# Double-buffered pair tiles and a new placement of the background steps of the gated delta rule among the projection units

A Trainium2 kernel in Tile, reviewed for correctness before it was run.

## The reference

~~~python
import jax, jax.numpy as jnp
from jax import lax
import numpy as np
D_MODEL = 1024
BATCH = 1
SEQ = 2048
DEPTH = 1
DEC_BATCH = 8
DEC_SEQ = 16
PAST_LEN = 128
CHUNK = 64
GDN_HEADS = 4
GDN_HEAD_DIM = 128
GDN_WIDTH = GDN_HEADS * GDN_HEAD_DIM
SC_WIDTH = D_MODEL - GDN_WIDTH
GDN_CONV = 4
SC_CONV = 3
D_FF = -(-8 * D_MODEL // (3 * 256)) * 256
EPS = 1e-6
OFF_QKV = 3 * GDN_WIDTH
OFF_Z = OFF_QKV + GDN_WIDTH
OFF_B = OFF_Z + GDN_HEADS
OFF_A = OFF_B + GDN_HEADS
OFF_SB = OFF_A + SC_WIDTH
OFF_SC = OFF_SB + SC_WIDTH
IN_DIM = OFF_SC + SC_WIDTH
kernel_name = 'hybrid_gdn_shortconv_stream_step'
def rmsnorm(x, g):
    xf = x.astype(jnp.float32)
    y = xf * lax.rsqrt(jnp.mean(xf * xf, axis=-1, keepdims=True) + EPS)
    return (y * g.astype(jnp.float32)).astype(x.dtype)
def l2norm(x):
    return x * lax.rsqrt(jnp.sum(x * x, axis=-1, keepdims=True) + EPS)
def causal_dwconv(x, prev, w):
    width = w.shape[0]
    L = x.shape[1]
    xp = jnp.concatenate([prev.astype(x.dtype), x], axis=1)
    y = xp[:, 0:L] * w[0]
    for i in range(1, width):
        y = y + xp[:, i:i + L] * w[i]
    return y, xp[:, xp.shape[1] - (width - 1):]
def gated_delta_rule(q, k, v, g, beta, S0, chunk):
    B, L, H, DK = q.shape
    DV = v.shape[-1]
    N = L // chunk
    def blk(t):
        return jnp.moveaxis(t.reshape((B, N, chunk, H) + t.shape[3:]), 3, 2)
    q, k, v, beta = blk(q), blk(k), blk(v), blk(beta)
    g = jnp.cumsum(blk(g), axis=-1)
    idx = jnp.arange(chunk)
    causal = idx[:, None] >= idx[None, :]
    strict = idx[:, None] > idx[None, :]
    decay = jnp.exp(jnp.where(causal, g[..., :, None] - g[..., None, :], -jnp.inf))
    kb = k * beta[..., None]
    A = jnp.where(strict, jnp.einsum('bnhid,bnhjd->bnhij', kb, k) * decay, 0.0)
    eye = jnp.eye(chunk, dtype=jnp.float32)
    rhs = jnp.concatenate([v * beta[..., None], kb * jnp.exp(g)[..., None]], axis=-1)
    sol = lax.linalg.triangular_solve(eye + A, rhs, left_side=True, lower=True, unit_diagonal=True)
    u, w = sol[..., :DV], sol[..., DV:]
    qk = jnp.einsum('bnhid,bnhjd->bnhij', q, k) * decay
    qg = q * jnp.exp(g)[..., None]
    g_last = g[..., -1]
    k_tail = k * jnp.exp(g_last[..., None] - g)[..., None]
    a_last = jnp.exp(g_last)
    def step(S, xs):
        qg_c, qk_c, u_c, w_c, kt_c, al_c = xs
        v_new = u_c - jnp.einsum('bhcd,bhde->bhce', w_c, S)
        o = jnp.einsum('bhcd,bhde->bhce', qg_c, S) + jnp.einsum('bhij,bhje->bhie', qk_c, v_new)
        S = S * al_c[..., None, None] + jnp.einsum('bhcd,bhce->bhde', kt_c, v_new)
        return S, o
    xs = tuple(jnp.moveaxis(t, 1, 0) for t in (qg, qk, u, w, k_tail, a_last))
    S, o = lax.scan(step, S0.astype(jnp.float32), xs)
    o = o.transpose(1, 0, 3, 2, 4).reshape(B, L, H, DV)
    return o, S
def hybrid_layer(x, conv_prev, S0, sc_prev, norm_mix_pre, w_in, conv_qkv_w, a_log, dt_bias,
                 gdn_norm_w, conv_sc_w, w_o, norm_mix_post, norm_ffn_pre, w_gate, w_up, w_down,
                 norm_ffn_post):
    B, L, _ = x.shape
    chunk = min(CHUNK, L)
    h = rmsnorm(x, norm_mix_pre)
    P = h @ w_in
    qkv_in = P[..., :OFF_QKV]
    z = P[..., OFF_QKV:OFF_Z]
    b_raw = P[..., OFF_Z:OFF_B].astype(jnp.float32)
    a_raw = P[..., OFF_B:OFF_A].astype(jnp.float32)
    sc_b = P[..., OFF_A:OFF_SB]
    sc_c = P[..., OFF_SB:OFF_SC]
    sc_h = P[..., OFF_SC:]
    qkv, conv_new = causal_dwconv(qkv_in, conv_prev, conv_qkv_w)
    qkv = jax.nn.silu(qkv.astype(jnp.float32))
    q = l2norm(qkv[..., :GDN_WIDTH].reshape(B, L, GDN_HEADS, GDN_HEAD_DIM)) * (GDN_HEAD_DIM ** -0.5)
    k = l2norm(qkv[..., GDN_WIDTH:2 * GDN_WIDTH].reshape(B, L, GDN_HEADS, GDN_HEAD_DIM))
    v = qkv[..., 2 * GDN_WIDTH:].reshape(B, L, GDN_HEADS, GDN_HEAD_DIM)
    beta = jax.nn.sigmoid(b_raw)
    g = -jnp.exp(a_log.astype(jnp.float32)) * jax.nn.softplus(a_raw + dt_bias.astype(jnp.float32))
    o, S_new = gated_delta_rule(q, k, v, g, beta, S0, chunk)
    zf = z.astype(jnp.float32).reshape(B, L, GDN_HEADS, GDN_HEAD_DIM)
    o = (rmsnorm(o, gdn_norm_w) * jax.nn.silu(zf)).reshape(B, L, GDN_WIDTH).astype(x.dtype)
    sc_y, sc_new = causal_dwconv(sc_c * sc_h, sc_prev, conv_sc_w)
    sc_out = sc_b * sc_y
    mix = jnp.concatenate([o, sc_out.astype(x.dtype)], axis=-1) @ w_o
    x = x + rmsnorm(mix, norm_mix_post)
    h = rmsnorm(x, norm_ffn_pre)
    f = (jax.nn.silu(h @ w_gate) * (h @ w_up)) @ w_down
    x = x + rmsnorm(f, norm_ffn_post)
    return x, conv_new, S_new, sc_new
def setup_inputs(seed: int = 0) -> dict:
    key = jax.random.key(seed)
    ks = jax.random.split(key, 24)
    f32 = jnp.float32
    def nrm(k, shape, scale):
        return jax.random.normal(k, shape, f32) * scale
    def gain(k, shape):
        return 1.0 + 0.02 * jax.random.normal(k, shape, f32)
    dt = jnp.exp(jax.random.uniform(ks[9], (DEPTH, GDN_HEADS), f32, np.log(1e-3), np.log(1e-1)))
    return {
        'x_prompt': nrm(ks[0], (BATCH, SEQ, D_MODEL), 1.0),
        'x_sample': nrm(ks[1], (DEC_BATCH, DEC_SEQ, D_MODEL), 1.0),
        'cache_gdn_conv': nrm(ks[2], (DEPTH, DEC_BATCH, GDN_CONV - 1, 3 * GDN_WIDTH), 1.0),
        'state_gdn': nrm(ks[3], (DEPTH, DEC_BATCH, GDN_HEADS, GDN_HEAD_DIM, GDN_HEAD_DIM), 0.05),
        'cache_sc_conv': nrm(ks[4], (DEPTH, DEC_BATCH, SC_CONV - 1, SC_WIDTH), 1.0),
        'norm_mix_pre': gain(ks[5], (DEPTH, D_MODEL)),
        'w_in': nrm(ks[6], (DEPTH, D_MODEL, IN_DIM), D_MODEL ** -0.5),
        'conv_qkv_w': nrm(ks[7], (DEPTH, GDN_CONV, 3 * GDN_WIDTH), GDN_CONV ** -0.5),
        'a_log': jnp.log(jax.random.uniform(ks[8], (DEPTH, GDN_HEADS), f32, 1.0, 16.0)),
        'dt_bias': dt + jnp.log(-jnp.expm1(-dt)),
        'gdn_norm_w': gain(ks[10], (DEPTH, GDN_HEAD_DIM)),
        'conv_sc_w': nrm(ks[11], (DEPTH, SC_CONV, SC_WIDTH), SC_CONV ** -0.5),
        'w_o': nrm(ks[12], (DEPTH, D_MODEL, D_MODEL), D_MODEL ** -0.5),
        'norm_mix_post': gain(ks[13], (DEPTH, D_MODEL)),
        'norm_ffn_pre': gain(ks[14], (DEPTH, D_MODEL)),
        'w_gate': nrm(ks[15], (DEPTH, D_MODEL, D_FF), D_MODEL ** -0.5),
        'w_up': nrm(ks[16], (DEPTH, D_MODEL, D_FF), D_MODEL ** -0.5),
        'w_down': nrm(ks[17], (DEPTH, D_FF, D_MODEL), D_FF ** -0.5),
        'norm_ffn_post': gain(ks[18], (DEPTH, D_MODEL)),
    }
def reference(x_prompt, x_sample, cache_gdn_conv, state_gdn, cache_sc_conv, norm_mix_pre, w_in,
              conv_qkv_w, a_log, dt_bias, gdn_norm_w, conv_sc_w, w_o, norm_mix_post, norm_ffn_pre,
              w_gate, w_up, w_down, norm_ffn_post):
    params = (norm_mix_pre, w_in, conv_qkv_w, a_log, dt_bias, gdn_norm_w, conv_sc_w, w_o,
              norm_mix_post, norm_ffn_pre, w_gate, w_up, w_down, norm_ffn_post)
    def run(x, conv0, s0, sc0):
        convs, states, scs = [], [], []
        for l in range(DEPTH):
            x, c, s, sc = hybrid_layer(x, conv0[l], s0[l], sc0[l], *[p[l] for p in params])
            convs.append(c)
            states.append(s)
            scs.append(sc)
        return x, jnp.stack(convs), jnp.stack(states), jnp.stack(scs)
    Bp = x_prompt.shape[0]
    zc = jnp.zeros((DEPTH, Bp, GDN_CONV - 1, 3 * GDN_WIDTH), x_prompt.dtype)
    zs = jnp.zeros((DEPTH, Bp, GDN_HEADS, GDN_HEAD_DIM, GDN_HEAD_DIM), jnp.float32)
    zsc = jnp.zeros((DEPTH, Bp, SC_CONV - 1, SC_WIDTH), x_prompt.dtype)
    y_prompt, conv_p, state_p, sc_p = run(x_prompt, zc, zs, zsc)
    y_sample, conv_s, state_s, sc_s = run(x_sample, cache_gdn_conv, state_gdn, cache_sc_conv)
    return (y_prompt, y_sample, conv_p, state_p, sc_p, conv_s, state_s, sc_s)
_drawn_inputs = setup_inputs
def setup_inputs(seed=0):
    import zlib
    import numpy as np
    out = dict(_drawn_inputs(seed))
    spreads = {}
    factors = {'gdn_norm_w': 5.744, 'norm_mix_post': 3.327, 'norm_ffn_pre': 3.429, 'norm_ffn_post': 5.037}
    for name, (base, spread) in spreads.items():
        noise = np.random.default_rng([zlib.crc32(name.encode()), seed]).standard_normal(out[name].shape)
        drawn = base * np.exp(spread * noise) if base else spread * noise
        out[name] = __import__('jax').numpy.asarray(drawn.astype(out[name].dtype))
    for name, factor in factors.items():
        out[name] = (out[name] * factor).astype(out[name].dtype)
    return out
~~~

## The kernel before

This version passed the check below.

Parts that the change does not touch are left out, as marked.

~~~python
from contextlib import ExitStack
import numpy as np
import concourse.bass as bass
import concourse.tile as tile
from concourse import mybir
from concourse._compat import with_exitstack
F32 = mybir.dt.float32
F32R = mybir.dt.float32r
BF16 = mybir.dt.bfloat16
AF = mybir.ActivationFunctionType
ALU = mybir.AluOpType
PSUM = bass.MemoryType.PSUM
DRAM = bass.MemoryType.DRAM
P = 128
D = 1024
KD = D // P
H = 4
DFF = 2816
NF = DFF // P
NT = 17
SAMPLE = 16
NS = 8
LS = 16
EPS = 1e-6
NEG = -1.0e30
GROUPS = [[0, 1, 16], [2, 3], [4, 5, 6], [7, 8, 9], [10, 11, 12], [13, 14, 15]]
SUPER = [[0, 1], [2, 3], [4, 5]]
MAXT = max(len(g) for g in GROUPS)
W1 = MAXT * P
W2 = 2 * W1
BLOCKS = [(c, b) for c in "kqvz" for b in range(4)]
BLOCKS += [(c, b) for i in (0, 2) for c, b in (("C", i), ("H", i), ("C", i + 1), ("H", i + 1), ("B", i), ("B", i + 1))]
NPAIR = len(BLOCKS) // 2
TLS = True
O_SPLIT = 14
NPD, NPT, NPG = 4, 2, 2
NX, NX0, NW, NWR, NST, NACC = 56, 32, 8, 4, 2, 3
PLAN = [(0, 0, 0, 0, 3, 2, 2, 2, 1, 1, 1, 1, 1, 0), (0, 0, 0, 0, 3, 3, 2, 2, 1, 1, 1, 1, 1, 1),
        (0, 0, 0, 0, 3, 3, 2, 2, 1, 1, 1, 1, 1, 1)]
NWB = 12
NDA = 6
NDR = 4
NWE = 2
NSP = 2
NDW = 21
FGROUPS = [list(range(0, 6)), list(range(6, 12)), list(range(12, 17))]
FPLACE = {t: (gi, i) for gi, g in enumerate(FGROUPS) for i, t in enumerate(g)}
FCHUNKS = [range(0, 4), range(4, 8), range(8, 12), range(12, 16), range(16, 22)]
FCH = {f: (ch, kk) for ch, c in enumerate(FCHUNKS) for kk, f in enumerate(c)}
CONSTS = {"ident": (0, 128), "ones": (128, 256), "tri_p": (256, 384), "tri_s": (384, 512),
          "blk_s": (512, 640), "smask": (640, 648), "neg_p": (648, 776), "neg_s": (776, 904)}
NCONST = 904
# ... lines 53 to 94 left out
):
    nc = tc.nc
    V, A, G, T = nc.vector, nc.scalar, nc.gpsimd, nc.tensor
    const = ctx.enter_context(tc.tile_pool(name="const", bufs=1))
    dram = ctx.enter_context(tc.tile_pool(name="dram", bufs=1, space=DRAM))
    mixd = [dram.tile([P, KD, P], F32, name=f"mixd{t}") for t in range(NT)]
    wsums = [dram.tile([P, 4, 512], F32, name=f"wsums{p}") for p in range(NPAIR)]
    kTd, qTd, ktd, vtd, szd, aud, qkd = ([dram.tile([P, H, len(g), P], F32, name=f"{nm}{gi}") for gi, g in enumerate(GROUPS)]
                                         for nm in ("kTd", "qTd", "ktd", "vtd", "szd", "aud", "qkd"))
    sad, sTd, sUd = ([dram.tile([sum(len(GROUPS[gi]) for gi in s), 4, H, 32, 32], F32, name=f"{nm}{si}")
                      for si, s in enumerate(SUPER)] for nm in ("sad", "sTd", "sUd"))
    hTd = [dram.tile([P, KD, len(g) * P], F32, name=f"hTd{gi}") for gi, g in enumerate(FGROUPS)]
    partd = [[dram.tile([len(g) // 2, P, 7, len(c) // 2, P], F32, name=f"partd{gi}_{ch}") for ch, c in enumerate(FCHUNKS)]
             for gi, g in enumerate(FGROUPS)]
    lastd = [dram.tile([P, 2, len(c) // 2, P], F32, name=f"lastd{ch}") for ch, c in enumerate(FCHUNKS)]
    fsplit = [dram.tile([P, 7, 2, 512], F32, name=f"fsplit{f}") for f in range(NF)]
    x2d = [dram.tile([P, D], F32, name=f"x2d{t}") for t in range(NT)]
    cst = const.tile([P, NCONST], F32, name="cst")
# ... lines 113 to 115 left out
    vec = const.tile([P, 17], F32, name="vec")
# ... lines 117 to 120 left out
    neghalf = const.tile([P, 4 * MAXT], F32, name="neghalf")
    V.memset(neghalf, -0.5)
    def rstd(small, ss, n, scale, eps, tag):
        m = small.tile([P, n], F32, tag=tag + "m", name=tag + "m")
        V.tensor_scalar(out=m, in0=ss, scalar1=scale, scalar2=eps, op0=ALU.mult, op1=ALU.add)
        r = small.tile([P, n], F32, tag=tag + "r", name=tag + "r")
# ... lines 127 to 134 left out
    with ExitStack() as ph:
        psd = ps_p.enter_context(tc.tile_pool(name="psd", bufs=NPD, space=PSUM))
        pst = ps_p.enter_context(tc.tile_pool(name="pst", bufs=NPT, space=PSUM))
        gp = ph.enter_context(tc.tile_pool(name="gdn", bufs=1))
        small = ph.enter_context(tc.tile_pool(name="small", bufs=2))
        ps_g = ph.enter_context(ExitStack())
        psg = ps_g.enter_context(tc.tile_pool(name="psg", bufs=NPG, space=PSUM))
        def dbank():
            return psd.tile([P, 512], F32, tag="d", name="dbank")
        def tbank():
            return pst.tile([P, 512], F32, tag="t", name="tbank")
        def obank():
            return bank()
        def bank():
            return psg.tile([P, 512], F32, tag="g", name="gbank")
        junkq = gp.tile([P, P], BF16, name="junkq")
        ub = [gp.tile([P, H, P], F32, name=f"ub{i}") for i in range(2)]
        proj = ExitStack()
        wp = proj.enter_context(tc.tile_pool(name="wp", bufs=1, side="right"))
        cp = proj.enter_context(tc.tile_pool(name="cp", bufs=2, side="right"))
        hp = [proj.enter_context(tc.tile_pool(name="hp0", bufs=NX0, side="right"))]
        spare = proj.enter_context(ExitStack())
        wf = spare.enter_context(tc.tile_pool(name="wf", bufs=1, side="right", reuse_waits="tile"))
        mid = ph.enter_context(ExitStack())
        wk = mid.enter_context(tc.tile_pool(name="wk", bufs=1))
        top = mid.enter_context(ExitStack())
        junko = wk.tile([P, P], BF16, name="junko")
        xcount = [0]
        def top_pool(name):
            top.close()
            return top.enter_context(tc.tile_pool(name=name, bufs=1, reuse_waits="tile"))
        xs = top_pool("xs")
        def xtile(name):
            i = xcount[0] % NX
            xcount[0] += 1
            return (hp[0] if i < NX0 else hp[1]).tile([P, W1], F32R, tag="x", name=name)
        def spread(r, n, rb):
            w = min(n, MAXT)
            for q in range(n // w):
                rg = xs.tile([P, W2], F32, tag="sq", name="rg")[:, :w * P]
# ... lines 175 to 189 left out
        def row_factors(hs, c):
            rb = xs.tile([P, W2], F32, tag="rb", name="rb")[:, :c]
            for k, h in enumerate(hs):
                if k == 0:
                    V.tensor_mul(rb, h, h)
                else:
                    sq = xs.tile([P, W2], F32, tag="sq", name="sq")[:, :c]
# ... lines 197 to 205 left out
        def x_rows(t0, c):
            hs = []
            for k in range(KD):
                h = xs.tile([P, W2], F32, tag="h", name="xraw", bufs=KD)[:, :c]
# ... lines 210 to 218 left out
        PX = ("B11", "T1", "T2", "T3", "B21", "B22", "T4")
# ... lines 220 to 227 left out
        def x_ops(hs):
            X = {}
# ... lines 230 to 242 left out
        def x_first(tiles):
# ... lines 244 to 247 left out
            for k in range(KD):
                raw = xs.tile([P, W2], F32, tag="h", name="xraw", bufs=KD)[:, :c]
                raws.append(raw)
                (nc.sync if k < 6 else nc.scalar).dma_start(out=raw, in_=xs0[k])
                xk = cp.tile([P, W1], F32, tag="s", name="xk", bufs=3)
# ... lines 253 to 263 left out
            rb = spread(r, n, xs.tile([P, W2], F32, tag="rb", name="rb"))
# ... lines 265 to 267 left out
        def gate_prep(gi, terms):
# ... lines 269 to 279 left out
            def sm(nm, w=4 * MAXT):
                return small.tile([P, w], F32, tag=nm, name=nm)
# ... lines 282 to 300 left out
            nG, eG, tl, eL = (gp.tile([P, 4 * MAXT], F32, name=f"{nm}{gi}") for nm in ("nG", "eG", "tl", "eL"))
# ... lines 302 to 310 left out
            if npr < n:
# ... lines 312 to 318 left out
                eLs = gp.tile([P, 4 * NS], F32, name="eLs")
                A.activation(eLs, ps[:, 128:128 + 4 * NS], AF.Exp)
            m = 4 * n
            V.tensor_scalar_mul(nG[:, :m], ps[:, :m], -1.0)
            A.activation(eG[:, :m], ps[:, :m], AF.Exp)
            A.activation(eL[:, :m], ps[:, 64:64 + m], AF.Exp)
            V.tensor_add(tl[:, :m], ps[:, 64:64 + m], nG[:, :m])
            A.activation(tl[:, :m], tl[:, :m], AF.Exp)
            ps = tbank()
            T.transpose(ps[:m, :P], nG[:, :m], ident)
            rw = new("s", W1)[:4 * MAXT, :P]
            V.tensor_scalar_mul(rw[:m], ps[:m, :P], -1.0)
            grow = dram.tile([4 * MAXT, P], F32, name=f"grow{tiles[0]}")
            nc.scalar.dma_start(out=grow[:m], in_=rw[:m])
            ssq = gp.tile([P, MAXT, H], F32, name=f"ssq{gi}")
            return dict(sb=sb, nG=nG, eG=eG, tl=tl, eL=eL, eLs=eLs, grow=grow, ssq=ssq)
        def dt_prep(t, i, gt):
            dt = wk.tile([P, H, P], F32, tag="QK", name="dt")
            nc.sync.dma_start(out=dt, in_=gt["grow"][4 * i:4 * i + 4].partition_broadcast(P))
            for h in range(H):
                V.scalar_tensor_tensor(dt[:, h, :], dt[:, h, :], gt["nG"][:, 4 * i + h:4 * i + h + 1],
                                       neg_s if t == SAMPLE else neg_p, op0=ALU.add, op1=ALU.add)
            A.activation(dt, dt, AF.Exp)
            return dt
        def wtile():
            return wp.tile([P, 2, 512], F32R, tag="w", name="w", bufs=NW)
        def wsplit(v, e):
            w = wtile()
            A.copy(w[:, 0], v)
            e.tensor_tensor(out=w[:, 1], in0=v, in1=w[:, 0].bitcast(F32), op=ALU.subtract)
            return w
        wcount = [0]
        def raw_tile():
            wcount[0] += 1
            if wcount[0] % 2 and first_phase[0]:
                return wf.tile([P, 512], F32, tag="wr", name="wr", bufs=4)
            return wp.tile([P, 512], F32, tag="wr", name="wr", bufs=NWR)
        def quad(p, i):
            return w_in[2 * p + i // 2, :, 4 * (i % 2):4 * (i % 2) + 4].rearrange("p k c -> p (k c)")
        def plain_weights(p):
# ... lines 359 to 361 left out
            W = [wsplit(r, G if i < 3 else V) for i, r in enumerate(raw)]
# ... lines 363 to 390 left out
        def new(tag, w=W2):
            return cp.tile([P, w], F32, tag=tag, name=tag, bufs={"R": 2, "acc": NACC, "s": 3, "kv": 3}[tag])
        def conv_plain(tiles, ci, ps):
# ... lines 394 to 398 left out
            R = new("R", 3 + W2)
# ... lines 400 to 404 left out
            if npr < n:
                Rs = cp.tile([P, NS, 3 + LS], F32, tag="Rs", name="Rs")
# ... lines 407 to 428 left out
        def k_post(gi, h, raw):
            gt, n = gts[gi], len(GROUPS[gi])
            c = n * P
            ps = transposed(raw, n)
            ss = small.tile([P, MAXT], F32, tag="ssk", name="ssk")
            for i in range(n):
                A.activation(junkq, ps[:, i * P:(i + 1) * P], AF.Square, accum_out=ss[:, i:i + 1])
            rk = rstd(small, ss[:, :n], n, 1.0, EPS, "rk")
            V.tensor_mul(rk, rk, gt["sb"].rearrange("p (t h) -> p t h", h=H)[:, :n, h])
            kt = new("kv", W1).rearrange("p (t d) -> p t d", d=P)
            V.tensor_mul(kt[:, :n], ps[:, :c].rearrange("p (t d) -> p t d", d=P), rk.unsqueeze(2).broadcast_to([P, n, P]))
            nc.scalar.dma_start(out=ktd[gi][:, h], in_=kt[:, :n])
            ps = transposed(kt.rearrange("p t d -> p (t d)"), n)
            o = new("kv", W1)
            A.copy(o[:, :c], ps[:, :c])
            nc.scalar.dma_start(out=kTd[gi][:, h].rearrange("p t c -> p (t c)"), in_=o[:, :c])
        def q_post(gi, h, raw):
            gt, n = gts[gi], len(GROUPS[gi])
            nc.scalar.dma_start(out=qTd[gi][:, h].rearrange("p t c -> p (t c)"), in_=raw)
            ps = transposed(raw, n)
            for i in range(n):
                A.activation(junkq, ps[:, i * P:(i + 1) * P], AF.Square, accum_out=gt["ssq"][:, i, h:h + 1])
        def v_post(gi, h, raw):
            gt, n = gts[gi], len(GROUPS[gi])
            ps = transposed(raw, n)
            vt = new("kv", W1).rearrange("p (t d) -> p t d", d=P)
            V.tensor_mul(vt[:, :n], ps[:, :n * P].rearrange("p (t d) -> p t d", d=P),
                         gt["sb"].rearrange("p (t h) -> p t h", h=H)[:, :n, h].unsqueeze(2).broadcast_to([P, n, P]))
            nc.scalar.dma_start(out=vtd[gi][:, h], in_=vt[:, :n])
        post = {"k": k_post, "q": q_post, "v": v_post}
        CI = {"q": 0, "k": 4, "v": 8}
        def z_post(gi, h, sz):
            nc.scalar.dma_start(out=szd[gi][:, h].rearrange("p t c -> p (t c)"), in_=sz)
        def mix_out(gi, b, v):
            for i, t in enumerate(GROUPS[gi]):
                nc.scalar.dma_start(out=mixd[t][:, 4 + b, :], in_=v[:, i * P:(i + 1) * P])
        def plain_unit(p, q, s):
# ... lines 466 to 473 left out
            if n == MAXT and p == q == 0:
                gts[gi] = gate_prep(gi, list(enumerate(X)))
            elif p == q == 0:
                gts[gi] = gate_prep(gi, list(enumerate(X)))
            ty, b = BLOCKS[2 * p + q]
            w = scw[:, b, :]
            if ty in post:
                post[ty](gi, b, conv_plain(tiles, CI[ty] + b, ps))
            elif ty == "z":
                sz = new("acc")[:, :c]
                A.activation(sz, ps[:, :c], AF.Silu)
                z_post(gi, b, sz)
            elif ty == "C":
                cs = new("R", 3 + W2)
                A.copy(cs[:, :c], ps[:, :c])
                held[gi] = cs
            elif ty == "H":
# ... lines 491 to 498 left out
                if npr < n:
                    us = cp.tile([P, NS, 3 + LS], F32, tag="Rs", name="us")
# ... lines 501 to 511 left out
        def product(ps, w, b, first):
            for k in range(KD // 2):
                c = slice(k * P, (k + 1) * P)
                for ci, (x_, y_) in enumerate(((0, 0), (0, 1), (1, 0))):
                    T.matmul(ps, w[:, x_, c], b[k][y_], start=(first and k == 0 and ci == 0),
                             stop=(k == KD // 2 - 1 and ci == 2), skip_group_check=not first)
        def paired_unit(si, p):
            g1, g2 = SUPER[si]
            X, W = xops[si], ready.pop((si, p))
# ... lines 521 to 530 left out
            if p == 0:
                lo, hi = list(range(KD // 2)), list(range(KD // 2, KD))
                gts[g1] = gate_prep(g1, list(zip(lo, X["B11"])) + list(zip(hi, X["B21"])))
                gts[g2] = gate_prep(g2, list(zip(lo, X["T1"])) + list(zip(lo, X["B11"])) + list(zip(hi, X["B22"])))
            fetch()
            u2 = s1
# ... lines 537 to 579 left out
                for a, b in ((a1, b), (a2, b_)):
                    mix_out(g1, b, a[:, h1])
                    mix_out(g2, b, a[:, h2])
        def where(t):
            gi = next(k for k, g in enumerate(GROUPS) if t in g)
            i = GROUPS[gi].index(t)
            si, s = divmod(gi, 2)
            return gi, i, si, i + (len(GROUPS[SUPER[si][0]]) if s else 0)
        def load(t, nm, d, tag=None, bufs=1):
            gi, i, _, _ = where(t)
            r = wk.tile([P, H, P], F32, tag=tag or nm, name=nm + "l", bufs=bufs)
            nc.sync.dma_start(out=r, in_=d[gi][:, :, i])
            return r
        def pair_tile(t):
            gi, i, si, o = where(t)
            kT, qT = load(t, "kT", kTd), load(t, "qT", qTd)
            dt = dt_prep(t, i, gts[gi])
            psA, psQ = bank(), bank()
            for h in range(H):
                T.matmul(psA[:, h * P:(h + 1) * P], kT[:, h, :], kT[:, h, :], start=True, stop=True)
                T.matmul(psQ[:, h * P:(h + 1) * P], kT[:, h, :], qT[:, h, :], start=True, stop=True)
            au = wk.tile([P, H, P], F32, tag="AU", name="AU")
            V.tensor_mul(au, psA.rearrange("p (h i) -> p h i", h=H), dt)
            V.tensor_mul(dt, psQ.rearrange("p (h i) -> p h i", h=H), dt)
            for b in range(4):
                r = slice(32 * b, 32 * b + 32)
                nc.scalar.dma_start(out=sad[si][o, b].rearrange("h j i -> j h i"), in_=au[r, :, r])
            nc.scalar.dma_start(out=aud[gi][:, :, i], in_=au)
            nc.scalar.dma_start(out=qkd[gi][:, :, i], in_=dt)
        def solve_stage(si):
            m = sum(len(GROUPS[gi]) for gi in SUPER[si]) * 16
            As = wk.tile([P, 2 * H * P], F32, tag="As", name="As").rearrange("p (j i) -> p j i", j=32)
            Ts = wk.tile([P, 2 * H * P], F32, tag="Ts", name="Ts").rearrange("p (j i) -> p j i", j=32)
            nc.sync.dma_start(out=As[:m], in_=sad[si].rearrange("t b h j i -> (t b h) j i"))
            V.memset(Ts[:m], 0.0)
            V.memset(Ts[:m].rearrange("p i j -> p (i j)")[:, 0:1024:33], 1.0)
            for j in range(31):
                if j in (6, 12, 20):
                    yield
                pr = wk.tile([P, 256], F32, tag="pr", name="pr")
                a, b = 31 - j, j + 1
                p3 = pr[:m, :a * b].rearrange("p (i c) -> p i c", c=b)
                V.tensor_mul(p3, As[:m, j, j + 1:32].unsqueeze(2).broadcast_to([m, a, b]),
                             Ts[:m, j, 0:b].unsqueeze(1).broadcast_to([m, a, b]))
                V.tensor_sub(Ts[:m, j + 1:32, 0:b], Ts[:m, j + 1:32, 0:b], p3)
            nc.sync.dma_start(out=sTd[si].rearrange("t b h j i -> (t b h) j i"), in_=Ts[:m])
            V.tensor_copy(As[:m].rearrange("p j i -> p i j"), Ts[:m])
            nc.sync.dma_start(out=sUd[si].rearrange("t b h j i -> (t b h) j i"), in_=As[:m])
        def level_tile(t):
            gi, i, si, o = where(t)
            s = t == SAMPLE
            U = ub[nu[0] % 2]
# ... lines 632 to 638 left out
            au = wk.tile([P, H, P], F32, tag="AU", name="AUl")
            nc.sync.dma_start(out=au, in_=aud[gi][:, :, i])
            for b in range(4):
                r = slice(32 * b, 32 * b + 32)
                nc.sync.dma_start(out=au[r, :, r], in_=sTd[si][o, b].rearrange("h j i -> j h i"))
            ps = bank()
            xs = wk.tile([P, H, 64], F32, tag="xs", name="xs")
            for h in range(H):
                for b in (0, 64):
                    r1, r2 = slice(b, b + 32), slice(b + 32, b + 64)
                    T.matmul(ps[r2, h * 32:h * 32 + 32], au[r1, h, r2], au[r1, h, r1], start=True, stop=True)
            for b in (32, 96):
                A.copy(xs[b:b + 32, :, 0:32], ps[b:b + 32, 0:128].rearrange("p (h c) -> p h c", h=H))
# ... lines 652 to 657 left out
            for b in (0, 64):
                r1, r2 = slice(b, b + 32), slice(b + 32, b + 64)
                V.tensor_scalar_mul(U[r1, :, r2], ps2[r1, 0:128].rearrange("p (h c) -> p h c", h=H), -1.0)
                if b == 0:
                    V.tensor_scalar_mul(au[r2, :, r1], ps1[r2, 0:128].rearrange("p (h c) -> p h c", h=H), -1.0)
            G.memset(au[0:32, :, 32:64], 0.0)
            lo, hi = slice(0, 64), slice(64, 128)
            ps = bank()
            for h in range(H):
                T.matmul(ps[hi, h * 64:h * 64 + 64], au[lo, h, hi], au[lo, h, lo], start=True, stop=True)
            xs = wk.tile([P, H, 64], F32, tag="xs", name="xs")
            A.copy(xs[hi], ps[hi, 0:256].rearrange("p (h c) -> p h c", h=H))
            ps = bank()
            for h in range(H):
                T.matmul(ps[lo, h * 64:h * 64 + 64], xs[hi, h, :], U[hi, h, hi], start=True, stop=True)
            V.tensor_scalar_mul(U[lo, :, hi], ps[lo, 0:256].rearrange("p (h c) -> p h c", h=H), -1.0)
        def halves(tag):
            v = wk.tile([P, 2 * H * P], F32, tag=tag, name=tag).rearrange("p (q h c) -> p q h c", q=2, h=H)
            return v[:, 0], v[:, 1]
        def tile_loads(t):
            return {nm: load(t, nm, d) for nm, d in
                    (("kT", kTd), ("vt", vtd), ("kt", ktd), ("qT", qTd), ("QK", qkd), ("sz", szd))}
        h4 = lambda a: a.rearrange("p (h d) -> p h d", h=H)
        def bc(a):
            return a.unsqueeze(2).broadcast_to([P, H, P])
        def out_stage(t, i, o, gt, ld):
            sso = small.tile([P, H], F32, tag="sso", name="sso")
            for h in range(H):
                A.activation(junko, o[:, h, :], AF.Square, accum_out=sso[:, h:h + 1])
            e = small.tile([P, H], F32, tag="sqe", name="sqe")
            V.tensor_scalar(out=e, in0=gt["ssq"][:, i, :], scalar1=EPS, scalar2=P * P * EPS, op0=ALU.add, op1=ALU.mult)
            V.tensor_add(e, e, sso)
            f = rstd(small, e, H, 1.0 / P, 0.0, "of")
            V.tensor_mul(o, o, bc(f))
            ps = obank()
            for h in range(H):
                T.transpose(ps[:, h * P:(h + 1) * P], o[:, h, :], ident)
            V.scalar_tensor_tensor(o, h4(ps), g_hd, ld["sz"], op0=ALU.mult, op1=ALU.mult)
            nc.scalar.dma_start(out=mixd[t][:, 0:4, :], in_=o)
        def chunk_stage(t, ld, S):
            gi, i, _, _ = where(t)
            gt = gts[gi]
            eG = gt["eG"][:, 4 * i:4 * i + 4]
            ps = bank()
            for h in range(H):
                T.matmul(ps[:, h * P:(h + 1) * P], ld["kT"][:, h, :], S[:, h, :], start=True, stop=True)
            r, yt = halves("As")
            kl, o = halves("Ts")
            V.tensor_mul(r, h4(ps), bc(eG))
            V.tensor_sub(r, ld["vt"], r)
            ps = bank()
            U = inv[t]
            for h in range(H):
                T.matmul(ps[:, h * P:(h + 1) * P], U[:, h, :], r[:, h, :], start=True, stop=True)
            A.copy(yt, h4(ps))
            G.tensor_tensor(out=kl, in0=ld["kt"], in1=bc(gt["tl"][:, 4 * i:4 * i + 4]), op=ALU.mult)
            ps = bank()
            for h in range(H):
                T.matmul(ps[:, h * P:(h + 1) * P], kl[:, h, :], yt[:, h, :], start=True, stop=True)
            Sn = gp.tile([P, H, P], F32, tag="S", name="S", bufs=2)
            for h in range(H):
                V.scalar_tensor_tensor(Sn[:, h, :], S[:, h, :], gt["eL"][:, 4 * i + h:4 * i + h + 1],
                                       ps[:, h * P:(h + 1) * P], op0=ALU.mult, op1=ALU.add)
            ps = obank()
            for h in range(H):
                T.matmul(ps[:, h * P:(h + 1) * P], ld["qT"][:, h, :], S[:, h, :], start=True, stop=True)
            V.tensor_mul(o, h4(ps), bc(eG))
            ps = obank()
            for h in range(H):
                T.matmul(ps[:, h * P:(h + 1) * P], ld["QK"][:, h, :], yt[:, h, :], start=True, stop=True)
            V.tensor_add(o, o, h4(ps))
            out_stage(t, i, o, gt, ld)
            return Sn
        def sample_stage(t, ld):
            gi, i, _, _ = where(t)
            gt = gts[gi]
            kz = sp.tile([P, NS * (P + LS)], F32, tag="kz", name="kz").rearrange("p (s x) -> p s x", s=NS)
            qz = sp.tile([P, NS * (P + LS)], F32, tag="qz", name="qz").rearrange("p (s x) -> p s x", s=NS)
            G.memset(kz, 0.0)
            G.memset(qz, 0.0)
            r, yt = halves("As")
            kl, o = halves("Ts")
            G.tensor_tensor(out=kl, in0=ld["kt"], in1=bc(gt["tl"][:, 4 * i:4 * i + 4]), op=ALU.mult)
            neG = small.tile([P, H], F32, tag="neG", name="neG")
            V.tensor_scalar_mul(neG, gt["eG"][:, 4 * i:4 * i + 4], -1.0)
            for h in range(H):
                st = sp.tile([P, NS, P], F32, tag="st", name="st", bufs=2)
                tc.keep_in_program_order(nc.sync.dma_start(out=st, in_=state[:, h].rearrange("s k v -> k s v")))
                G.tensor_copy(kz[:, :, 0:LS], ld["kT"][:, h, :].rearrange("p (s l) -> p s l", s=NS))
                G.tensor_copy(qz[:, :, 0:LS], ld["qT"][:, h, :].rearrange("p (s l) -> p s l", s=NS))
                kf, qf = kz.rearrange("p s x -> p (s x)"), qz.rearrange("p s x -> p (s x)")
                psk, psq = bank(), bank()
                for s in range(NS):
                    T.matmul(psk[:, :P], kf[:, s * P:(s + 1) * P], st[:, s, :], start=(s == 0), stop=(s == NS - 1))
                for s in range(NS):
                    T.matmul(psq[:, :P], qf[:, s * P:(s + 1) * P], st[:, s, :], start=(s == 0), stop=(s == NS - 1))
                V.scalar_tensor_tensor(r[:, h, :], psk[:, :P], neG[:, h:h + 1], ld["vt"][:, h, :],
                                       op0=ALU.mult, op1=ALU.add)
                V.tensor_scalar_mul(o[:, h, :], psq[:, :P], gt["eG"][:, 4 * i + h:4 * i + h + 1])
                ps = bank()
                T.matmul(ps[:, :P], inv[t][:, h, :], r[:, h, :], start=True, stop=True)
                A.copy(yt[:, h, :], ps[:, :P])
                ps = bank()
                T.matmul(ps[:, :P], ld["QK"][:, h, :], yt[:, h, :], start=True, stop=True)
                V.tensor_add(o[:, h, :], o[:, h, :], ps[:, :P])
                for q in range(2):
                    ye = sp.tile([P, 4, P], F32, tag="ye", name="ye")
# ... lines 765 to 767 left out
                    sq = st[:, 4 * q:4 * q + 4, :]
                    V.tensor_mul(sq, sq, bc(gt["eLs"][:, NS * h + 4 * q:NS * h + 4 * q + 4]))
                    V.tensor_add(sq, sq, h4(ps))
                nc.scalar.dma_start(out=state_s[:, h].rearrange("s k v -> k s v"), in_=st)
            out_stage(t, i, o, gt, ld)
        gts, xops, held, done, inv, nu = {}, {}, {}, [], {}, [0]
        first_phase = [True]
        xops[0] = x_first(GROUPS[0])
# ... lines 776 to 779 left out
        cw = gp.tile([P, 12, 4], F32, name="cw")
        scw = gp.tile([P, 4, 3], F32, name="scw")
        nc.scalar.dma_start(out=cw, in_=conv_w)
        nc.scalar.dma_start(out=scw, in_=sc_w)
        cch = gp.tile([P, 12, NS, 3], F32, name="cch")
        sch = gp.tile([P, 4, NS, 2], F32, name="sch")
        nc.scalar.dma_start(out=cch, in_=cache_c)
        nc.scalar.dma_start(out=sch, in_=cache_s)
        hist = gp.tile([P, 12, 3], F32, name="hist")
        shist = gp.tile([P, 4, 2], F32, name="shist")
        G.memset(hist, 0.0)
        G.memset(shist, 0.0)
        al = gp.tile([P, 4], F32, name="al")
        nega = gp.tile([P, 4], F32, name="nega")
# ... lines 794 to 796 left out
        gsct = gp.tile([16, 1], F32, name="gsct")
        nc.scalar.dma_start(out=gsct, in_=gsc)
        gbia = gp.tile([16, 1], F32, name="gbia")
# ... lines 800 to 803 left out
        wba = gp.tile([P, KD, 16], F32R, name="wba")
        A.copy(wba[:, :, 0:8], wba_r)
        V.tensor_sub(wba[:, :, 8:16], wba_r, wba[:, :, 0:8].bitcast(F32))
        S0 = gp.tile([P, H, P], F32, tag="S", name="S_init", bufs=2)
# ... lines 808 to 842 left out
        for n, (p, s) in enumerate(seq):
# ... lines 844 to 847 left out
            if s == 0:
                step(PLAN[0][p])
                if p == NPAIR - 3:
                    xs = top_pool("xs")
# ... lines 852 to 854 left out
            if s:
                fetch()
                if not worder or worder[0][0]:
                    if first_phase[0]:
                        first_phase[0] = False
        spare.close()
        hp.append(spare.enter_context(tc.tile_pool(name="hp1", bufs=NX - NX0, side="right", reuse_waits="tile")))
        nc.scalar.dma_start(out=conv_s, in_=cch)
        nc.scalar.dma_start(out=sc_s, in_=sch)
        for si in (1, 2):
            xops[si] = x_ops(staged)
            for p in range(NPAIR):
                if p == 4:
                    bg.append(steps(si))
                step(PLAN[si][p])
                if si == 1 and p == NPAIR - 3:
                    xs = top_pool("xs")
# ... lines 872 to 876 left out
        op = ps_o.enter_context(tc.tile_pool(name="op", bufs=1, reuse_waits="tile", side="right"))
        gpost = op.tile([P, D], F32, name="gpost")
        nc.sync.dma_start(out=gpost, in_=rows_[0].partition_broadcast(P))
        ojunk = op.tile([P, 512], BF16, name="ojunk")
        woh, wol = [], []
        for k in range(KD):
            wr = op.tile([P, D], F32, tag="xo", name="wor", bufs=2)
            nc.sync.dma_start(out=wr, in_=w_o[k])
            wh = op.tile([P, D], F32R, name=f"woh{k}")
            wl = op.tile([P, D], F32R, name=f"wol{k}")
# ... lines 887 to 890 left out
        def o_tile(t):
            mr = op.tile([P, KD, P], F32, tag="mr", name="mr")
            nc.sync.dma_start(out=mr, in_=mixd[t])
            xt = op.tile([P, D], F32, tag="xo", name="xo", bufs=2)
            nc.sync.dma_start(out=xt, in_=x[t])
            pss = [dbank(), dbank()]
            for kh in range(2):
                mh = op.tile([P, KD // 2, P], F32R, tag="mh", name="mh", bufs=3)
                ml = op.tile([P, KD // 2, P], F32R, tag="ml", name="ml", bufs=3)
# ... lines 900 to 908 left out
            ss = op.tile([P, 4], F32, tag="oss", name="oss", bufs=2)
# ... lines 910 to 922 left out
            hx = op.tile([P, D], F32, tag="hx", name="hx")
            V.tensor_scalar_mul(hx, xt, r)
            ht = op.tile([P, KD, P], F32, tag="ht", name="ht")
            for n in range(2):
                ps = bank() if pft is None else pft.tile([P, 512], F32, tag="t", name="ftbank")
# ... lines 928 to 943 left out
        pft = ps_p.enter_context(tc.tile_pool(name="pft", bufs=8 - NPD - NPT, space=PSUM, reuse_waits="tile"))
# ... lines 945 to 947 left out
    def fbank():
# ... lines 949 to 951 left out
        return pool.tile([P, 512], F32, tag=tag, name="fbank")
    dring, dprep, cast = {}, [], []
    def down_chunk(ch):
        c = len(FCHUNKS[ch]) // 2
        def load(q):
            r = []
            for f in (FCHUNKS[ch][2 * q], FCHUNKS[ch][2 * q + 1]):
                t = dr.tile([P, D], F32, tag="dr", name="dr", bufs=4)
# ... lines 960 to 962 left out
        def part(i, q):
# ... lines 964 to 975 left out
            w = pool.tile([P, 2, 512], F32R, tag="dw", name="dw", bufs=b)
# ... lines 977 to 982 left out
        for lo in range(0, c, 2):
            qs = range(lo, min(lo + 2, c))
            for q in qs:
                raw[q] = load(q)
                yield
            for i in range(7):
# ... lines 989 to 1000 left out
    KH = KD // 2
    PARTS = ("B11", "T3", "T1", "T2", "B21", "T4", "B22")
    HW = max(len(g) for g in FGROUPS) * P // 2
    with ExitStack() as ph:
        fp = ph.enter_context(tc.tile_pool(name="fp", bufs=1, reuse_waits="tile"))
        def ffn_load(gi, fs):
            hw = len(FGROUPS[gi]) * P // 2
            for k in range(KD):
                h = fs.tile([P, 2 * HW], F32, tag="h", name="fh", bufs=KD)
# ... lines 1010 to 1014 left out
        def ffn_sums(gi, hs, fs):
            hw = len(FGROUPS[gi]) * P // 2
            t3 = []
            for k in range(KH):
                b11, b12, b21, b22 = blocks(gi, hs, k)
                t3.append(fs.tile([P, HW], F32, tag="t3", name="ft3", bufs=KH)[:, :hw])
# ... lines 1021 to 1023 left out
        def ffn_prep(gi, hs, t3):
            hw = len(FGROUPS[gi]) * P // 2
            X = {nm: ([], []) for nm in PARTS}
            for nm in PARTS:
                for k in range(KH):
# ... lines 1029 to 1034 left out
                    h = fp.tile([P, HW], F32R, tag=f"xh{nm}{k}", name="xh")
                    l = fp.tile([P, HW], F32R, tag=f"xl{nm}{k}", name="xl")
# ... lines 1037 to 1042 left out
        with tc.tile_pool(name="fs", bufs=1, reuse_waits="tile") as fs:
            hs = list(ffn_load(0, fs))
            hid = ffn_prep(0, hs, ffn_sums(0, hs, fs))
        fe = ph.enter_context(tc.tile_pool(name="fe", bufs=1, reuse_waits="tile"))
        nw, early, wl = [0], [], []
        def wpair():
            if early:
                return op.tile([P, 2, 512], F32R, tag=early.pop(0), name="fw")
            pool, b = (fe, NWE) if nw[0] % NWB < NWE else (fb, NWB - NWE)
            nw[0] += 1
            return pool.tile([P, 2, 512], F32R, tag="w", name="fw", bufs=b)
        def gu_weights(gi, f):
            rg = fe.tile([P, D], F32, tag="rg", name="rg", bufs=2)
            ru = fe.tile([P, D], F32, tag="ru", name="ru", bufs=2)
# ... lines 1057 to 1064 left out
            else:
                nc.sync.dma_start(out=rg, in_=w_gu[f, 0].rearrange("p k c -> p (k c)"))
                wl[:] = [nc.sync.dma_start(out=ru, in_=w_gu[f, 1].rearrange("p k c -> p (k c)"))]
                s = [fe.tile([P, 512], F32, tag=nm, name=nm) for nm in ("sA", "sB", "sC", "sD")]
# ... lines 1069 to 1072 left out
            for i, (v, e) in enumerate(((a11, G), (s[2], V), (s[0], G), (s[1], V), (a12, G), (a22, G), (s[3], V))):
# ... lines 1074 to 1076 left out
                else:
                    A.copy(w[:, 0], v)
                    e.tensor_tensor(out=w[:, 1], in0=v, in1=w[:, 0].bitcast(F32), op=ALU.subtract)
                    if not gi and (i in (1, 2, 3, 6) or f < NSP):
                        nc.sync.dma_start(out=fsplit[f][:, i], in_=w.bitcast(F32))
                yield w[:, 0], w[:, 1]
        forder = [(gi, f) for gi in range(len(FGROUPS)) for f in range(NF)]
        fpend = []
        def ffetch(n=7):
            if n == 7 and not forder:
                return
            if not fpend or len(fpend[-1][2]) == 7:
                gi, f = forder.pop(0)
                fpend.append((gi, f, [], gu_weights(gi, f)))
            for _ in range(n):
                fpend[-1][2].append(next(fpend[-1][3]))
        def product(ps, w, b, first):
# ... lines 1094 to 1096 left out
            for k in range(KH):
                c = slice(k * P, (k + 1) * P)
                for ci, (w_, b_) in enumerate(((wh, bh), (wh, bl), (wl, bh))):
                    T.matmul(ps, w_[:, c], b_[k][:, :hw], start=(first and k == 0 and ci == 0),
                             stop=(k == KH - 1 and ci == 2), skip_group_check=not first)
        def gu_start(gi, f, X):
            hw = len(FGROUPS[gi]) * P // 2
# ... lines 1104 to 1117 left out
        fb = ph.enter_context(tc.tile_pool(name="fb", bufs=1, reuse_waits="tile"))
        side = ExitStack()
        fd = side.enter_context(tc.tile_pool(name="fd", bufs=1, reuse_waits="tile", side="right"))
        ffetch(5 - NWE)
        def gate_up(gi, f, X, banks):
# ... lines 1123 to 1125 left out
            def ct(nm):
                return fb.tile([P, HW], F32, tag=nm, name=nm)[:, :hw]
# ... lines 1128 to 1149 left out
            if kk % 2 == 0:
                a11 = fb.tile([P, HW], F32, tag="a11", name="a11", bufs=2)
                a21 = fb.tile([P, HW], F32, tag="a21", name="a21", bufs=2)
                held[gi] = a11, a21
                v1, v2 = a11[:, :hw], a21[:, :hw]
            else:
                a11, a21 = held[gi]
                pt = fb.tile([P, 6, HW], F32, tag="pt", name="pt")
# ... lines 1158 to 1175 left out
        for gi in range(len(FGROUPS)):
# ... lines 1177 to 1180 left out
            for f in range(NF):
# ... lines 1182 to 1189 left out
                elif f == 10:
                    side.close()
                    dr = late.enter_context(tc.tile_pool(name="dr", bufs=1, reuse_waits="tile", side="right"))
                    c = len(FCHUNKS[0]) // 2
                    a = dr.tile([P, 2, c * P], F32, name="ar0")
                    nc.sync.dma_start(out=a, in_=partd[0][0][0, :, 0:2].rearrange("p i q c -> p i (q c)"))
                    first_parts = [dr.tile([P, 2, c * P], F32R, name=f"as0{i}") for i in range(2)]
# ... lines 1197 to 1203 left out
    with ExitStack() as ph:
        dn = ph.enter_context(tc.tile_pool(name="dn", bufs=1, reuse_waits="tile"))
        MC = max(len(c) for c in FCHUNKS)
# ... lines 1207 to 1223 left out
        def split(v, e, first=False):
            n = v.shape[-1]
            a = dn.tile([P, 2, MC * P // 2], F32R, tag="as", name="as", bufs=NDA)
# ... lines 1227 to 1231 left out
        def load_parts(src, lo, hi):
            n = src.shape[-2] * P
            a = dn.tile([P, 4, MC * P // 2], F32, tag="ar", name="ar", bufs=3)
            nc.sync.dma_start(out=a[:, :hi - lo, :n], in_=src[:, lo:hi].rearrange("p i q c -> p i (q c)"))
            return [a[:, i, :n] for i in range(hi - lo)]
        def product(ps, ch, a, i, start):
            c = len(FCHUNKS[ch]) // 2
            while (ch, i, c - 1) not in dring:
                prep_step(1)
            for q in range(c):
# ... lines 1242 to 1245 left out
        def finish(v, places):
            xt = dr.tile([P, D], F32, tag="dr", name="xr", bufs=4)
            for p0, (r0, n) in places:
                load_x2(xt, p0, r0, n)
            ss = dn.tile([P, 2], F32, tag="ss2", name="fss2", bufs=2)
# ... lines 1251 to 1265 left out
        def down_pair(ch, u, last):
# ... lines 1267 to 1272 left out
            if u not in acc:
                acc[u] = dn.tile([P, 4, 512], F32, name=f"acc{gi}_{j}")
# ... lines 1275 to 1292 left out
        def down_single(ch, u):
            src = lastd[ch]
            a1, a2 = load_parts(src, 0, 2)
            if u not in acc:
                acc[u] = dn.tile([P, 2, 512], F32, name="accs")
# ... lines 1298 to 1313 left out
        for ch, chunk in enumerate(FCHUNKS):
            end = ch == len(FCHUNKS) - 1
            if ch == 1:
                gpo = dn.tile([P, D], F32, name="gpo")
                nc.sync.dma_start(out=gpo, in_=rows_[1].partition_broadcast(P))
                junk = dn.tile([P, 512], BF16, name="junkd")
            spare = 0 if end else NDW - 7 * (len(chunk) // 2) + 2
            for k, u in enumerate(pairs):
                down_pair(ch, u, k == len(pairs) - 1)
                if k == 0 and not end:
                    down_single(ch, single)
                elif 2 <= k <= 6:
# ... lines 1326 to 1355 left out
_OUTS = [("y", (NT, P, D)), ("conv_p", (P, 12, 3)), ("sc_p", (P, 4, 2)), ("state_p", (P, H, P)),
         ("conv_s", (P, 12, NS, 3)), ("sc_s", (P, 4, NS, 2)), ("state_s", (NS, H, P, P))]
def kernel(**inputs):
# ... lines 1359 to 1362 left out
    for name, a in pack(inputs).items():
        arrays[f"in_{name}"] = a
        args.append(nc.dram_tensor(f"in_{name}", a.shape, mybir.dt.from_np(a.dtype), kind="ExternalInput").ap())
    for name, shape in _OUTS:
        args.append(nc.dram_tensor(f"out_{name}", shape, F32, kind="ExternalOutput").ap())
# ... lines 1368 to 1382 left out
~~~

## The change

The change lets two consecutive pair tiles overlap. Odd tiles borrow the idle "kt", "sz" and "vt" slots, and the two decay tiles share the halves of one "As" slot instead of passing through "QK". `PLAN` then emits all pair tiles of a super-group in one burst at p=4, and the rest of that super-group's background work in a second burst at p=6. Early emission should let the serial chunk chain run beneath the remaining projection matmuls and finish sooner. SBUF and PSUM use should not grow.

~~~diff
--- before.py
+++ after.py
@@ -34,10 +34,10 @@
 TLS = True
 O_SPLIT = 14
 NPD, NPT, NPG = 4, 2, 2
 NX, NX0, NW, NWR, NST, NACC = 56, 32, 8, 4, 2, 3
-PLAN = [(0, 0, 0, 0, 3, 2, 2, 2, 1, 1, 1, 1, 1, 0), (0, 0, 0, 0, 3, 3, 2, 2, 1, 1, 1, 1, 1, 1),
-        (0, 0, 0, 0, 3, 3, 2, 2, 1, 1, 1, 1, 1, 1)]
+PLAN = [(0, 0, 0, 0, 5, 0, 9, 0, 0, 0, 0, 0, 0, 0), (0, 0, 0, 0, 6, 0, 10, 0, 0, 0, 0, 0, 0, 0),
+        (0, 0, 0, 0, 6, 0, 10, 0, 0, 0, 0, 0, 0, 0)]
 NWB = 12
 NDA = 6
 NDR = 4
 NWE = 2
@@ -331,16 +331,14 @@
             grow = dram.tile([4 * MAXT, P], F32, name=f"grow{tiles[0]}")
             nc.scalar.dma_start(out=grow[:m], in_=rw[:m])
             ssq = gp.tile([P, MAXT, H], F32, name=f"ssq{gi}")
             return dict(sb=sb, nG=nG, eG=eG, tl=tl, eL=eL, eLs=eLs, grow=grow, ssq=ssq)
-        def dt_prep(t, i, gt):
-            dt = wk.tile([P, H, P], F32, tag="QK", name="dt")
+        def dt_prep(t, i, gt, dt):
             nc.sync.dma_start(out=dt, in_=gt["grow"][4 * i:4 * i + 4].partition_broadcast(P))
             for h in range(H):
                 V.scalar_tensor_tensor(dt[:, h, :], dt[:, h, :], gt["nG"][:, 4 * i + h:4 * i + h + 1],
                                        neg_s if t == SAMPLE else neg_p, op0=ALU.add, op1=ALU.add)
             A.activation(dt, dt, AF.Exp)
-            return dt
         def wtile():
             return wp.tile([P, 2, 512], F32R, tag="w", name="w", bufs=NW)
         def wsplit(v, e):
             w = wtile()
@@ -589,25 +587,36 @@
             gi, i, _, _ = where(t)
             r = wk.tile([P, H, P], F32, tag=tag or nm, name=nm + "l", bufs=bufs)
             nc.sync.dma_start(out=r, in_=d[gi][:, :, i])
             return r
+        def halves(tag):
+            v = wk.tile([P, 2 * H * P], F32, tag=tag, name=tag).rearrange("p (q h c) -> p q h c", q=2, h=H)
+            return v[:, 0], v[:, 1]
+        dts, npair = [], [0]
         def pair_tile(t):
             gi, i, si, o = where(t)
-            kT, qT = load(t, "kT", kTd), load(t, "qT", qTd)
-            dt = dt_prep(t, i, gts[gi])
+            odd = npair[0] % 2
+            npair[0] += 1
+            kT = load(t, "kT", kTd, "kt" if odd else "kT")
+            qT = load(t, "qT", qTd, "sz" if odd else "qT")
+            if not odd:
+                dts[:] = halves("As")
+            dt = dts[odd]
+            dt_prep(t, i, gts[gi], dt)
             psA, psQ = bank(), bank()
             for h in range(H):
                 T.matmul(psA[:, h * P:(h + 1) * P], kT[:, h, :], kT[:, h, :], start=True, stop=True)
                 T.matmul(psQ[:, h * P:(h + 1) * P], kT[:, h, :], qT[:, h, :], start=True, stop=True)
-            au = wk.tile([P, H, P], F32, tag="AU", name="AU")
+            au = wk.tile([P, H, P], F32, tag="vt" if odd else "AU", name="AU")
             V.tensor_mul(au, psA.rearrange("p (h i) -> p h i", h=H), dt)
             V.tensor_mul(dt, psQ.rearrange("p (h i) -> p h i", h=H), dt)
             for b in range(4):
                 r = slice(32 * b, 32 * b + 32)
                 nc.scalar.dma_start(out=sad[si][o, b].rearrange("h j i -> j h i"), in_=au[r, :, r])
             nc.scalar.dma_start(out=aud[gi][:, :, i], in_=au)
             nc.scalar.dma_start(out=qkd[gi][:, :, i], in_=dt)
         def solve_stage(si):
+            npair[0] = 0
             m = sum(len(GROUPS[gi]) for gi in SUPER[si]) * 16
             As = wk.tile([P, 2 * H * P], F32, tag="As", name="As").rearrange("p (j i) -> p j i", j=32)
             Ts = wk.tile([P, 2 * H * P], F32, tag="Ts", name="Ts").rearrange("p (j i) -> p j i", j=32)
             nc.sync.dma_start(out=As[:m], in_=sad[si].rearrange("t b h j i -> (t b h) j i"))
@@ -670,11 +679,8 @@
             ps = bank()
             for h in range(H):
                 T.matmul(ps[lo, h * 64:h * 64 + 64], xs[hi, h, :], U[hi, h, hi], start=True, stop=True)
             V.tensor_scalar_mul(U[lo, :, hi], ps[lo, 0:256].rearrange("p (h c) -> p h c", h=H), -1.0)
-        def halves(tag):
-            v = wk.tile([P, 2 * H * P], F32, tag=tag, name=tag).rearrange("p (q h c) -> p q h c", q=2, h=H)
-            return v[:, 0], v[:, 1]
         def tile_loads(t):
             return {nm: load(t, nm, d) for nm, d in
                     (("kT", kTd), ("vt", vtd), ("kt", ktd), ("qT", qTd), ("QK", qkd), ("sz", szd))}
         h4 = lambda a: a.rearrange("p (h d) -> p h d", h=H)
~~~

## The check

The check is the build for the chip, then a run in the instruction-level simulator with its race detector on. The run must end, and the outputs must be finite and agree with the reference within bounds. The ways it can end:

A. it passes
B. a data race: two accesses to the same memory (SBUF, PSUM or DRAM) that nothing orders, a PSUM bank conflict among them
C. a semaphore race: a wait that different increments can meet, or an increment or clear that is not ordered with a wait and can change what the wait sees
D. deadlock or hang: instructions wait on each other for ever, whether the build finds the cycle, the simulator stops, or the run times out
E. NaN or inf turns up in an output or on the way
F. wrong values: finite, but they differ from the reference by more than the check allows
G. a read of memory that was never written or still holds another tile's data, or an access out of bounds
H. the build refuses the kernel: no space, an operand or instruction that the hardware rules do not allow, or a check of the builder such as low-precision accumulation
I. the chip stops the program with an error

## The review, before the run

The bodies of `steps` and `step` are not shown, so their content is worked out from counts.

**Buffers of the new pair_tile.**
- `halves("As")` gives two [P, H, P] views of a [P, 1024] tile. That matches the shape `dt_prep` needs, and `grow[4*i:4*i+4].partition_broadcast(P)` fits it. Safe.
- An even call takes a new "As" tile and the next odd call uses its second half. The following even call waits until both are released. Nothing in the odd call depends on a later "As" tile, so there is no slot cycle.
- Super 0 has 5 tiles, so the fifth takes a fresh "As" and leaves its second half unused and unread. `npair[0] = 0` in `solve_stage` restores parity, and the solve's own "As" queues behind it. Safe.
- The pair steps (5, 6, 6) are consecutive, so no chunk stage asks for "As" between an even and an odd tile.
- "kt", "sz", "vt", "kT", "qT" and "AU" are one-slot tags of equal shape in `wk`. The borrowed tiles are released before `tile_loads` takes those tags. SBUF size does not grow.
- `psA` and `psQ` take both banks of `psg` (NPG=2). The next pair waits for the two `tensor_mul` reads. Safe.
- The DMAs to `sad`, `aud` and `qkd` read `au` and `dt` before their slots return. The arithmetic is unchanged.

**PLAN.**
- The sums are 14, 16 and 16, as before. They equal 2n+4 for n = 5, 6, 6 tiles: n pair tiles, four solve pieces (`if j in (6, 12, 20): yield` cuts the solve in four), and n level-and-chunk steps.
- The old plan fits this exactly: pairs at p=4 and 5, solve at 6 and 7, one chunk step per unit from p=8.
- A chunk cannot lag far behind its level. `U = ub[nu[0] % 2]` has two buffers, and `chunk_stage` reads `inv[t]` directly from SBUF.

**The place that deserves the least trust: the 9 and 10 at p=6.**
- BLOCKS runs "kqvz" with four heads each and two blocks per unit. That puts k at p=0–1, q at 2–3, v at 4–5 and z at 6–7.
- Five or six pair steps at p=4 need only k and q, so they are legal.
- At p=6 the first four steps finish the solve. The remaining 5 or 6 are level and chunk steps.
- Each chunk needs `tile_loads(t)`, which includes `("sz", szd)` and reads `d[gi][:, :, i]` for all four heads.
- The only shown writer of `szd` is `z_post`, from the z blocks. At the p=6 step, heads 2 and 3 (p=7) cannot have been emitted. Heads 0 and 1 have not been emitted either if the step precedes the unit, as the visible order suggests.
- Tile orders a read only after writes that precede it in the code. The load of "sz" for tile 0 therefore has no producer, and the later `z_post` DMA becomes a write after it.
- `szd` tiles are separate named DRAM tiles, so no older valid data stands there. The load reads never-written DRAM.
- If nothing stops that read, NaN passes through `V.scalar_tensor_tensor(o, h4(ps), g_hd, ld["sz"], ...)` into `mixd`.
- The old plan's first chunk step at p=8 is the first point where all four z heads exist. Supers 1 and 2 have the same exposure.
- If chunks were instead deferred outside these steps, a burst of six `level_tile` calls would overwrite `ub` before use. That would give wrong values.
- A safe result needs a hidden gate in `steps` or `step`, and no shown line suggests one.

**Other points.** v is complete before p=6, so `vtd` is safe. The sample stage now runs well before `xs = top_pool("xs")` at p=11, provided its pool `sp` is open by p=6. That opening is not shown.

The read before write may surface as an uninitialised read, a build refusal, a stuck slot or a NaN.

A 0.29, B 0.02, C 0.01, D 0.10, E 0.13, F 0.04, G 0.33, H 0.07, I 0.01

Forecast: G.

## The result

The version produced NaN or inf.

~~~text
NonfiniteError: szd0_115 has 65536 nan elements, 100%
~~~

## The repair

A later version passed the same check. Against the failing version:

~~~diff
--- before.py
+++ after.py
@@ -22,27 +22,27 @@
 NS = 8
 LS = 16
 EPS = 1e-6
 NEG = -1.0e30
 GROUPS = [[0, 1, 16], [2, 3], [4, 5, 6], [7, 8, 9], [10, 11, 12], [13, 14, 15]]
 SUPER = [[0, 1], [2, 3], [4, 5]]
 MAXT = max(len(g) for g in GROUPS)
 W1 = MAXT * P
 W2 = 2 * W1
-BLOCKS = [(c, b) for c in "kqvz" for b in range(4)]
+BLOCKS = [("z", 0), ("z", 1)] + [(c, b) for c in "kqv" for b in range(4)] + [("z", 2), ("z", 3)]
 BLOCKS += [(c, b) for i in (0, 2) for c, b in (("C", i), ("H", i), ("C", i + 1), ("H", i + 1), ("B", i), ("B", i + 1))]
 NPAIR = len(BLOCKS) // 2
 TLS = True
 O_SPLIT = 14
 NPD, NPT, NPG = 4, 2, 2
 NX, NX0, NW, NWR, NST, NACC = 56, 32, 8, 4, 2, 3
-PLAN = [(0, 0, 0, 0, 5, 0, 9, 0, 0, 0, 0, 0, 0, 0), (0, 0, 0, 0, 6, 0, 10, 0, 0, 0, 0, 0, 0, 0),
-        (0, 0, 0, 0, 6, 0, 10, 0, 0, 0, 0, 0, 0, 0)]
+PLAN = [(0, 0, 0, 0, 0, 6, 1, 1, 6, 0, 0, 0, 0, 0), (0, 0, 0, 0, 0, 7, 1, 1, 7, 0, 0, 0, 0, 0),
+        (0, 0, 0, 0, 0, 7, 1, 1, 7, 0, 0, 0, 0, 0)]
 NWB = 12
 NDA = 6
 NDR = 4
 NWE = 2
 NSP = 2
 NDW = 21
 FGROUPS = [list(range(0, 6)), list(range(6, 12)), list(range(12, 17))]
 FPLACE = {t: (gi, i) for gi, g in enumerate(FGROUPS) for i, t in enumerate(g)}
 FCHUNKS = [range(0, 4), range(4, 8), range(8, 12), range(12, 16), range(16, 22)]
@@ -843,19 +843,19 @@
                         break
                     except StopIteration:
                         bg.pop(0)
             return bool(bg)
         seq = [(p, s) for p in range(NPAIR) for s in range(2)]
         seq[1:3] = seq[2:0:-1]
         for n, (p, s) in enumerate(seq):
             if n == 1:
                 xops[1] = x_plain(GROUPS[1])
-            if (p, s) == (4, 0):
+            if (p, s) == (5, 0):
                 bg.append(steps(0))
             if s == 0:
                 step(PLAN[0][p])
                 if p == NPAIR - 3:
                     xs = top_pool("xs")
                     staged = x_stage(1)
             for q in range(2):
                 plain_unit(p, q, s)
             if s:
@@ -864,19 +864,19 @@
                     if first_phase[0]:
                         first_phase[0] = False
         spare.close()
         hp.append(spare.enter_context(tc.tile_pool(name="hp1", bufs=NX - NX0, side="right", reuse_waits="tile")))
         nc.scalar.dma_start(out=conv_s, in_=cch)
         nc.scalar.dma_start(out=sc_s, in_=sch)
         for si in (1, 2):
             xops[si] = x_ops(staged)
             for p in range(NPAIR):
-                if p == 4:
+                if p == 5:
                     bg.append(steps(si))
                 step(PLAN[si][p])
                 if si == 1 and p == NPAIR - 3:
                     xs = top_pool("xs")
                     staged = x_stage(2)
                 paired_unit(si, p)
         nc.scalar.dma_start(out=conv_p, in_=hist)
         nc.scalar.dma_start(out=sc_p, in_=shist)
         proj.close()
~~~

## Which parts matter

Each of these was run through the same check:

- only the part of the repair at lines 31 to 31 (from `BLOCKS = [(c, b) for c in "kqvz" for b in range(4)]`) of the failing version: produced NaN or inf ("NonfiniteError: qTd0_97 has 32768 nan elements, 50%")
- only the part of the repair at lines 38 to 39 (from `PLAN = [(0, 0, 0, 0, 5, 0, 9, 0, 0, 0, 0, 0, 0, 0), (0, 0, 0, 0, 6, 0,`) of the failing version: passed the check
- only the part of the repair at lines 852 to 852 (from `if (p, s) == (4, 0):`) of the failing version: produced NaN or inf, as before
- only the part of the repair at lines 873 to 873 (from `if p == 4:`) of the failing version: produced NaN or inf, as before

## Why

**The fault.** The two lines at fault are the new values `PLAN = [(0, 0, 0, 0, 5, 0, 9, ...`, which place 9 background steps at p=6 (10 for each later super-group). The change to `pair_tile` is not involved.

**Where z is produced.** `BLOCKS = [(c, b) for c in "kqvz" for b in range(4)]` is taken two blocks to a unit by `BLOCKS[2 * p + q]`. That puts k at p=0–1, q at p=2–3, v at p=4–5 and z at p=6–7. `z_post` is the only shown writer of `szd`, through `nc.scalar.dma_start(out=szd[gi][:, h]...`.

**Where z is consumed.** In the loop over `seq`, `step(PLAN[0][p])` runs at s == 0, before the `plain_unit(p, q, s)` calls of the same p. The swap `seq[1:3] = seq[2:0:-1]` touches only p=0 and p=1. So at p=6 the background steps are emitted before any z block of super-group 0.

**The count.** The body of `steps` is left out, so the count is inferred. Five pair tiles, four solve pieces (three yields in `solve_stage`) and five level-and-chunk steps make 14, which is the row sum of the old, failing and repaired plans for super-group 0. After 5 steps at p=4, the 9 at p=6 are four solve pieces and five chunk steps. The old plan and the repaired one both reach chunk steps only at p=8, after z is complete.

**The message.** `tile_loads` includes `("sz", szd)` and reads `d[gi][:, :, i]`, which is [128, 4, 128] = 65536 elements. The whole `szd0` is 128 × 4 × 3 × 128 = 196608. The tool reports 65536 NaN elements, 100%, so it saw one tile's load with all four heads unwritten. The simulator fills unwritten memory with NaN. Dependencies follow code order, so the load waits for no write, and the later `z_post` becomes a write after that read.

**What repairs it.** The PLAN lines alone passed. With them the pair burst is at p=5, and the last 6 or 7 steps come at p=8. By then p=6 and p=7 have emitted all the z writes. This is a cure, not a silencing: the load now follows its writer in code order and depends on it.

**What does not.**
- The new `BLOCKS` alone failed with "qTd0_97 has 32768 nan elements, 50%". It moves q to p=3–4, while the failing version's PLAN still runs the pair steps at p=4, before unit 4. Heads 2 and 3 of q are then unwritten, which is half of 65536. This confirms that a step precedes its own unit.
- The move at `if (p, s) == (4, 0):` alone still failed. By the same count it would push super-group 0's chunks into super-group 1's loop, and the burst there at p=6 would read z of super-group 1 too early. No tensor name is shown for that run, so the account is unconfirmed.
- The move at `if p == 4:` alone leaves super-group 0 untouched, so it cannot help.

With zero steps planned at p=4, the last two moves should change nothing once PLAN is repaired (that combination was not run). The `BLOCKS` reorder is not needed for correctness.

**Not settled.** The evidence does not show which tile of group 0 was loaded first, the exact body of `steps`, or whether the run with only the (4, 0) line changed printed the same tensor name.

## On a chip

Yes: the load would be issued without waiting for any z write and would pick up whatever that DRAM held, so `ld["sz"]` and the `mixd` rows made from it would be wrong. This rests on the code's order; nothing shown says what the DRAM would contain, so the wrong values could well be finite.

## The review in hindsight

The review named the cause exactly and chose another letter, G, at 0.33 against 0.13 for E. The deciding step was mapping "kqvz" to units and placing z at p=6–7, against a burst at p=6 whose chunk steps load `("sz", szd)`. Its step count (pairs, four solve pieces, chunks) led it there, and the measured 65536 elements at 100% fit its guess that the step comes before the unit.

The weak step was "The read before write may surface as an uninitialised read, a build refusal, a stuck slot or a NaN." It left the symptom open. The review had already noted that `szd` is a set of separately named DRAM tiles with no older data in them. Such a read crosses no other tile's bytes. It simply returns the NaN fill, and a check for non-finite values then reports it. Given that the simulator fills unwritten memory with NaN, that reasoning favours E; by its wording G also covers a read of never-written memory, so the letter turned on how the simulator reports such a read.

## What to carry to other kernels

When a schedule table moves background work earlier among producing units, list for each step every buffer it loads and the unit that writes it, and check that the writer is emitted first, including whether a step runs before or after its own unit. Reordering the producers needs the same check: moving two z blocks to the front here pushed q back one unit, and under the failing PLAN the pair steps broke instead. Automatic dependencies follow code order, so a load emitted before its writer is not delayed. Compare the NaN count with the shape of one load: here 100% and 50% matched four and two missing heads.
